# A change to a kernel

A Trainium2 kernel in Tile for eight cores. Each change is traced through the code before it is run; then its result is given, and at the end why.

## The inputs

From the reference program:

~~~python
D_MODEL = 1024
BATCH = 1
SEQ = 512
DEPTH = 2
GRID_W = 64
CTX_LEN = 256
Q_BLOCK = 128
ROPE_BASE = 10000.0
EPS = 1e-6
A_HEADS = 4
A_HD = 64
A_VD = 2 * A_HD
B_HEADS = 8
B_NOPE = 64
B_ROPE = 32
B_QK = B_NOPE + B_ROPE
B_VD = 64
B_QLORA = 384
B_KVLORA = 256
POOL_WINDOWS = (2, 4, 8, 16)
POOL_GROUP = 128
C_WIDTH = len(POOL_WINDOWS) * POOL_GROUP
D_WIDTH = 512
N_BRANCH = 4
BRANCH_W = 512
D_FF = 4 * D_MODEL
IN_SIZES = (2 * A_HEADS * A_HD, 2 * A_HEADS * A_HD, A_HEADS * A_VD,
            B_QLORA, B_KVLORA, B_ROPE,
            C_WIDTH,
            D_WIDTH, D_WIDTH, D_WIDTH,
            N_BRANCH * D_MODEL)
D_IN = sum(IN_SIZES)
kernel_name = 'hybrid_parallel_gated_diffusion_block'
_drawn_inputs = setup_float32
def setup_float32(seed: int = 0) -> dict:
    key = jax.random.key(0)
    ks = jax.random.split(key, 26)
    f32 = jnp.float32
    def nrm(k, shape, scale):
        return jax.random.normal(k, shape, f32) * scale
    def gain(k, shape, noise=0.05):
        return 1.0 + nrm(k, shape, noise)
    return {
        'x': nrm(ks[0], (BATCH, SEQ, D_MODEL), 1.0),
        'c': nrm(ks[1], (BATCH, D_MODEL), 1.0),
        'ctx': nrm(ks[2], (BATCH, CTX_LEN, D_MODEL), 1.0),
        'c_ctx': nrm(ks[3], (D_MODEL,), 1.0),
        'w_mod': nrm(ks[4], (DEPTH, D_MODEL, 6 * D_MODEL), D_MODEL ** -0.5),
        'b_mod': nrm(ks[5], (DEPTH, 6 * D_MODEL), 0.02),
        'g_norm1': gain(ks[6], (DEPTH, D_MODEL)),
        'g_norm2': gain(ks[7], (DEPTH, D_MODEL)),
        'w_in': nrm(ks[8], (DEPTH, D_MODEL, D_IN), D_MODEL ** -0.5),
        'gq_a': gain(ks[9], (DEPTH, A_HD)),
        'gk_a': gain(ks[10], (DEPTH, A_HD)),
        'lam_a': nrm(ks[11], (DEPTH, 4, A_HD), 0.1),
        'g_sub_a': gain(ks[12], (DEPTH, A_VD)),
        'g_cq': gain(ks[13], (DEPTH, B_QLORA)),
        'w_uq': nrm(ks[14], (DEPTH, B_QLORA, B_HEADS * B_QK), B_QLORA ** -0.5),
        'g_ckv': gain(ks[15], (DEPTH, B_KVLORA)),
        'w_ukv': nrm(ks[16], (DEPTH, B_KVLORA, B_HEADS * (B_NOPE + B_VD)), B_KVLORA ** -0.5),
        'gq_b': gain(ks[17], (DEPTH, B_QK)),
        'gk_b': gain(ks[18], (DEPTH, B_QK)),
        'w_pool': nrm(ks[19], (DEPTH, len(POOL_WINDOWS), POOL_GROUP, POOL_GROUP), POOL_GROUP ** -0.5),
        's_pool': gain(ks[20], (DEPTH, C_WIDTH), 0.1),
        'w_conv': nrm(ks[21], (DEPTH, 3, D_WIDTH), 3 ** -0.5),
        'w_branch': nrm(ks[22], (DEPTH, N_BRANCH, BRANCH_W, D_MODEL), BRANCH_W ** -0.5),
        'w_o': nrm(ks[23], (DEPTH, D_MODEL, D_MODEL), D_MODEL ** -0.5),
        'w_ff1': nrm(ks[24], (DEPTH, D_MODEL, D_FF), D_MODEL ** -0.5),
        'w_ff2': nrm(ks[25], (DEPTH, D_FF, D_MODEL), D_FF ** -0.5),
    }
def setup_float32(seed=0):
    import zlib
    import numpy as np
    out = dict(_drawn_inputs(seed))
    spreads = {}
    factors = {'gq_a': 8.0,
     'gk_a': 8.0,
     'lam_a': 3.855,
     'g_sub_a': 4.611,
     'g_cq': 8.0,
     'g_ckv': 8.0,
     'gq_b': 8.0,
     'gk_b': 8.0}
    for name, (base, spread) in spreads.items():
        noise = np.random.default_rng([zlib.crc32(name.encode()), seed]).standard_normal(out[name].shape)
        drawn = base * np.exp(spread * noise) if base else spread * noise
        out[name] = jnp.asarray(drawn.astype(out[name].dtype))
    for name, factor in factors.items():
        out[name] = (out[name] * factor).astype(out[name].dtype)
    return out
def setup_inputs():
    return {k: jnp.asarray(v).astype(jnp.bfloat16) for k, v in setup_float32(0).items()}
~~~

## The kernel

This version passes the check below. Parts that the changes do not touch are left out, as marked.

~~~python
import math
import numpy as np
import concourse.bass as bass
from concourse import mybir
from concourse.kernels.custom_comms import mesh
F32 = mybir.dt.float32
F16 = mybir.dt.float16
BF16 = mybir.dt.bfloat16
ACT = mybir.ActivationFunctionType
ALU = mybir.AluOpType
AX = mybir.AxisListType
G8 = [list(range(8))]
EPS = 1e-6
O_QA, O_KA, O_VA, O_CQ, O_CKV, O_KR, O_POOL, O_PB, O_PC, O_PX, O_G = (
# ... lines 15 to 70 left out
def kernel(tc, ins, outs):
    nc = tc.nc
    V, S, P, T = nc.vector, nc.scalar, nc.gpsimd, nc.tensor
# ... lines 74 to 79 left out
    with contextlib.ExitStack() as st:
        st.enter_context(tc.manual_schedule(engines={mybir.EngineType.SP, mybir.EngineType.Pool}))
# ... lines 82 to 90 left out
        def big(which=None):
            if which is None:
                which = order[0][turn[0] % len(order[0])]
                turn[0] += 1
            return pb.tile([128, 1024], F32, tag="p" + which, name="big")
        def tpt():
            return pt.tile([128, 1024], F16, tag="tp", name="tp")
        def tps():
            return pt.tile([128, 512], F32, tag="tp", name="tps")
        def kp(a):
            return a.rearrange("(k p) n -> p k n", p=128)
        def load_mod(l, W, eng, dep=None):
# ... lines 103 to 122 left out
        def load_qkv(l, W, eng, a, b, step=4):
# ... lines 124 to 139 left out
        def load_u(l, W, eng, dep=None):
# ... lines 141 to 185 left out
            w1 = ap.tile([128, 8, 512], BF16, tag="R13", name="wf1")
# ... lines 187 to 194 left out
        W, Wn = {}, {}
# ... lines 196 to 208 left out
        eps = cp.tile([128, 1], F32, name="eps")
# ... lines 210 to 222 left out
        def rstd_act(out, src, parts, g, scale, mid=None):
# ... lines 224 to 226 left out
        def mods_own(W):
            ps = tps()
            pv = ps[:, 0:24].rearrange("p (i c) -> p i c", i=6)
            for i in range(6):
                for k in range(8):
                    T.matmul(pv[:, i, :], lhsT=W["mod"][k // 4][:, k % 4, i * 128:(i + 1) * 128], rhs=cT[:, k, :], start=(k == 0), stop=(k == 7))
# ... lines 233 to 236 left out
            V.tensor_tensor(msum[:], mown[:], pvv[:, :, :, 1], ALU.add)
            V.tensor_tensor(mown[:], msum[:], W["bmod"][:].unsqueeze(2).to_broadcast([128, 6, 2]), ALU.add)
            return mown
        def mods_gather(l, W, mown):
            mg = ap.tile([128, 8, 12], F32, tag="mg%d" % l, name="mg")
            mesh.tile_mesh_allgather_device(tc, mg[:], mown[:].rearrange("p i b -> p (i b)"), "R p f -> S p R f", replica_groups=G8)
            mv = mg[:].rearrange("p r f -> p (r f)").rearrange("p (a k b) -> p a k b", a=6, b=2)
            AB = ap.tile([128, 2, 8, 2], F32, tag="AB%d" % l, name="AB")
            for z, i in ((0, 1), (1, 4)):
                tmp = sm.tile([128, 8, 2], F32, tag="ab_t", name="ab_t")
                V.tensor_scalar(tmp[:], mv[:, i], 1.0, None, ALU.add)
                V.tensor_tensor(AB[:, z], tmp[:], W["gn"][:, z, :].unsqueeze(2).to_broadcast([128, 8, 2]), ALU.mult)
            return mv, AB
        def gt_rep(mv, z):
# ... lines 251 to 253 left out
            P.tensor_scalar(rep[:, :, 0:64], mv[:, i, :, 0:1].to_broadcast([128, 8, 64]), sc, None, ALU.mult)
            P.tensor_scalar(rep[:, :, 64:96], mv[:, i, :, 1:2].to_broadcast([128, 8, 32]), sc, None, ALU.mult)
            return rep
        def gt_mm(rep, z, gt, tag):
            pg = big(tag)
            for k in range(8):
                T.matmul(pg[0:96, k * 128:(k + 1) * 128], lhsT=rep[:, k, :], rhs=ident[:], start=True, stop=True)
            S.copy(gt[:, z, 0:512], pg[0:96, 0:512])
            V.tensor_copy(gt[:, z, 512:1024], pg[0:96, 512:1024])
        def row_rstd(xh, nt):
# ... lines 264 to 266 left out
            for h, xp in enumerate(xh):
                w = xp.shape[-1]
                S.activation(scr[0:nt, o:o + w], xp, ACT.Square, scale=1024 ** -0.5, accum_out=ss[0:nt, h:h + 1])
                o += w
            sv = sm.tile([128, 1], F32, tag="ssv", name="ssv")
            if len(xh) == 2:
                V.tensor_tensor(sv[0:nt], ss[0:nt, 0:1], ss[0:nt, 1:2], ALU.add)
            else:
                V.tensor_scalar(sv[0:nt], ss[0:nt, 0:1], ss[0:nt, 1:2], ss[0:nt, 2:3], ALU.add, ALU.add)
# ... lines 276 to 278 left out
        def modulate16(xt, rstd, mv, AB, z, sh, nt, hT, hx=None, after=None):
            xn = t1_.tile([96, 1024], F16, tag="xn", name="xn")
            V.tensor_scalar(xn[0:nt, 0:512], xt[0:nt, 0:512], rstd, None, ALU.mult)
            S.activation(xn[0:nt, 512:1024], xt[0:nt, 512:1024], ACT.Copy, scale=rstd)
            tva = tpt()[:].rearrange("p (k c) -> p k c", k=8)
            tvb = tpt()[:].rearrange("p (k c) -> p k c", k=8)
            for k in range(8):
                tv = tva if k < 6 else tvb
                T.transpose(tv[:, k, 0:nt], xn[0:nt, k * 128:(k + 1) * 128], ident[0:nt, 0:nt])
            segs = [(0, 64, 0)] + ([(64, 96, 1)] if nt == 96 else [])
            for k in (6, 7):
                for a, b, c in segs:
                    S.activation(hT[:, k, a:b], tvb[:, k, a:b], ACT.Identity, scale=AB[:, z, k, c:c + 1], bias=mv[:, sh, k, c:c + 1])
            for g, k0, k1 in ((0, 0, 4), (1, 4, 6)):
                for a, b, c in segs:
# ... lines 294 to 296 left out
                    V.tensor_tensor(tw, tva[:, k0:k1, a:b], AB[:, z, k0:k1, c:c + 1].to_broadcast([128, k1 - k0, n]), ALU.mult)
                    V.tensor_tensor(hT[:, k0:k1, a:b], tw, mv[:, sh, k0:k1, c:c + 1].to_broadcast([128, k1 - k0, n]), ALU.add)
# ... lines 299 to 305 left out
        def gate_load(dst, dep):
            P.tensor_copy(dst, dep)
# ... lines 308 to 314 left out
        for l in range(2):
# ... lines 316 to 318 left out
            NT = 768 if L0 else 512
            ntile = 6 if L0 else 4
            nhl = 2 if L0 else 1
            mv, AB = mods[l]
            gb = W["gb"]
            ident96 = ident[0:96, 0:96]
# ... lines 325 to 327 left out
            if L0:
# ... lines 329 to 332 left out
                V.scalar_tensor_tensor(dlo[:], ident[0:96, 0:96], rs, dhi[:], ALU.mult, ALU.subtract)
                hLo = ap.tile([128, 8, 96], F16, tag="hLo", name="hLo")
                ph = big("C")
                pv = ph[:].rearrange("p (k c) -> p k c", k=8)
                for k in range(8):
                    T.matmul(pv[:, k, 0:96], lhsT=x0[:, k * 128:(k + 1) * 128], rhs=dhi[:], start=True, stop=False)
                    T.matmul(pv[:, k, 0:96], lhsT=x0[:, k * 128:(k + 1) * 128], rhs=dlo[:], start=False, stop=True)
                for k0 in (0, 4):
                    ks = slice(k0, k0 + 4)
                    t = tp_.tile([128, 4, 96], F32, tag="h0_t", name="h0_t")
                    for a, b, c in ((0, 64, 0), (64, 96, 1)):
                        n = b - a
                        V.tensor_tensor(t[:, :, a:b], pv[:, ks, a:b], AB[:, 0, ks, c:c + 1].to_broadcast([128, 4, n]), ALU.mult)
                        V.tensor_tensor(t[:, :, a:b], t[:, :, a:b], mv[:, 0, ks, c:c + 1].to_broadcast([128, 4, n]), ALU.add)
                    S.copy(hT[:, ks, :], t[:])
                    (P if k0 == 0 else V).tensor_tensor(hLo[:, ks, :], t[:], hT[:, ks, :], ALU.subtract)
                mesh.tile_mesh_allgather_device(tc, hg[:], hT[:].rearrange("p k c -> p (k c)"), "R p f -> S p R f", replica_groups=G8)
# ... lines 350 to 358 left out
            else:
# ... lines 360 to 362 left out
                mesh.tile_mesh_allgather_device(tc, hg[:], hx[:].rearrange("p k c -> p (k c)"), "R p f -> S p R f", replica_groups=G8)
# ... lines 364 to 367 left out
            P.tensor_tensor(C2[:], rope[:, 0:64].unsqueeze(1).to_broadcast([96, 2, 64]), gb2, ALU.mult)
            P.tensor_tensor(S2[:, :, 0:32], rope[:, 64:96].unsqueeze(1).to_broadcast([96, 2, 32]), gb2[:, :, 32:64], ALU.mult)
            P.tensor_tensor(S2[:, :, 32:64], rope[:, 96:128].unsqueeze(1).to_broadcast([96, 2, 32]), gb2[:, :, 0:32], ALU.mult)
            CB = ap.tile([96, 2, 32], F32, tag="CB", name="CB")
            SB = ap.tile([96, 2, 32], F32, tag="SB", name="SB")
            for z, o in ((0, 192), (1, 288)):
                P.tensor_tensor(CB[:, z], rope[:, 128:160], gb[:, o:o + 32], ALU.mult)
                P.tensor_tensor(SB[:, z, 0:16], rope[:, 160:176], gb[:, o + 16:o + 32], ALU.mult)
                P.tensor_tensor(SB[:, z, 16:32], rope[:, 176:192], gb[:, o:o + 16], ALU.mult)
            gnp = ap.tile([96, 64], F32, tag="gnp", name="gnp")
            P.tensor_tensor(gnp[:], gb[:, 128:192], gb[:, 224:288], ALU.mult)
            lp = ap.tile([128, 2, 64], F32, tag="lamp", name="lamp")
            ltv = W["lam"][:].rearrange("p (a b) -> p a b", a=4)
            P.tensor_tensor(lp[:], ltv[:, 0:4:2, :], ltv[:, 1:4:2, :], ALU.mult)
# ... lines 382 to 384 left out
            S.activation(le[:], ls[:], ACT.Exp)
            nlam = sm.tile([128, 1], F32, tag="nlam", name="nlam")
            V.tensor_tensor(nlam[:], le[:, 1:2], le[:, 0:1], ALU.subtract)
            V.tensor_scalar(nlam[:], nlam[:], -lam_init, None, ALU.add)
# ... lines 389 to 392 left out
            def own_proj(ps, a, b, lo):
                n = b - a
                for k in range(8):
                    T.matmul(ps[0:96, 0:n], lhsT=hT[:, k, :], rhs=wq[:, k, a:b], start=(k == 0), stop=(k == 7 and not lo))
                if lo:
                    for k in range(8):
                        T.matmul(ps[0:96, 0:n], lhsT=hLo[:, k, :], rhs=wq[:, k, a:b], start=False, stop=(k == 7))
            def colproj(ps, c0, c1, po=0):
                m = c1 - c0
                for k in range(8):
                    T.matmul(ps[po:po + m, 0:512], lhsT=w2[:, k, c0:c1], rhs=hgv[:, :, k, 0:64], start=(k == 0), stop=(k == 7))
                    if L0:
                        T.matmul(ps[po:po + m, 512:768], lhsT=w2[:, k, c0:c1], rhs=hgv[:, :, k, 64:96], start=(k == 0), stop=(k == 7))
            if L0:
                QA, KA, EA = 0, 96, 480
                QB, KB, EB = 0, 192, 576
            else:
                QA, KA, EA = 0, 32, 128
                QB, KB, EB = 0, 64, 256
            exsA = ap.tile([128, 8, EA], F16, tag="e1a", name="exsA")
            exsB = ap.tile([96, 8, EB], F16, tag="e1b", name="exsB")
            vs = ap.tile([96, 8, 256], F16, tag="vsh2", name="vs")
            vsv = vs[:].rearrange("p (h s) f -> p h s f", s=2)
            ptmp = ap.tile([96, 2048], F32, tag="e2b", name="ptmp")
            tt1, tt2 = ptmp[:, 0:1024], ptmp[:, 1024:2048]
            p1 = big("A")
            own_proj(p1[:, 0:512], O_CQ, O_CQ + 384, L0)
            own_proj(p1[:, 512:1024], O_CKV, O_CKV + 288, L0)
            p2 = big("B")
            own_proj(p2[:, 0:512], O_KA, O_KA + 512, L0)
            own_proj(p2[:, 512:1024], O_QA, O_QA + 512, L0)
            sqt = ap.tile([96, 1024], F32, tag="t6", name="sqt")
            ss3 = sm.tile([96, 3], F32, tag="ss3", name="ss3")
            for j, (a, b) in enumerate(((0, 384), (512, 768), (768, 800))):
                S.activation(sqt[:, a:b], p1[0:96, a:b], ACT.Square, scale=(b - a) ** -0.5, accum_out=ss3[:, j:j + 1])
            rs3 = sm.tile([96, 3], F32, tag="rs3", name="rs3")
            rstd_act(rs3[:], ss3[:], 96, 3, 1.0)
            lat16 = ap.tile([96, nhl, 640], F16, tag="mprod", name="lat16")
            if L0:
                latn = ap.tile([96, 640], F32, tag="qBg", name="latn")
                for (a, b, o, j) in ((0, 384, 0, 0), (512, 768, 384, 1)):
                    V.scalar_tensor_tensor(latn[:, o:o + b - a], p1[0:96, a:b], rs3[:, j:j + 1], gb[:, 320 + o:320 + o + b - a], ALU.mult, ALU.mult)
                    S.copy(lat16[:, 0, o:o + b - a], latn[:, o:o + b - a])
                    V.tensor_tensor(lat16[:, 1, o:o + b - a], latn[:, o:o + b - a], lat16[:, 0, o:o + b - a], ALU.subtract)
            else:
                for (a, b, o, j) in ((0, 384, 0, 0), (512, 768, 384, 1)):
                    V.scalar_tensor_tensor(lat16[:, 0, o:o + b - a], p1[0:96, a:b], rs3[:, j:j + 1], gb[:, 320 + o:320 + o + b - a], ALU.mult, ALU.mult)
            kB = ap.tile([96, 8, nhl, 96], F16, tag="kBms", name="kB")
            kr = sm.tile([96, 3, 32], F32, tag="kr", name="kr")
            V.scalar_tensor_tensor(kr[:, 0], p1[0:96, 768:800], rs3[:, 2:3], CB[:, 1], ALU.mult, ALU.mult)
            V.scalar_tensor_tensor(kr[:, 1, 0:16], p1[0:96, 784:800], rs3[:, 2:3], SB[:, 1, 0:16], ALU.mult, ALU.mult)
            V.scalar_tensor_tensor(kr[:, 1, 16:32], p1[0:96, 768:784], rs3[:, 2:3], SB[:, 1, 16:32], ALU.mult, ALU.mult)
            krt = sm.tile([96, 2, 32], F16, tag="krt", name="krt")
            P.tensor_tensor(kr[:, 2], kr[:, 0], kr[:, 1], ALU.add)
            P.tensor_copy(krt[:, 0], kr[:, 2])
            if L0:
# ... lines 449 to 456 stand in the diff
            p2v = p2[0:96, :].rearrange("p (z g d) -> p z g d", z=2, d=64)
            ssA16 = sm.tile([96, 16], F32, tag="ss16", name="ss16")
            V.reduce_sum(ssA16[:], sqt[:].rearrange("p (g d) -> p g d", d=64), AX.X)
            rsA16 = sm.tile([96, 16], F32, tag="rs16", name="rs16")
            rstd_act(rsA16[:], ssA16[:], 96, 16, 1.0 / 64)
            v1 = tt1.rearrange("p (z g d) -> p z g d", z=2, d=64)
            v2 = tt2.rearrange("p (z g d) -> p z g d", z=2, d=64)
# ... lines 464 to 566 stand in the diff
                r1 = tt2[:, 0:256].rearrange("p (h d) -> p h d", d=32)
                r2 = tt2[:, 256:512].rearrange("p (h d) -> p h d", d=32)
                for half in range(2):
                    src = pq[0:96, half * 512:half * 512 + 384].rearrange("p (g d) -> p g d", d=96)
                    hs = slice(half * 4, half * 4 + 4)
                    rb = rsB[:, half * 4:half * 4 + 4].unsqueeze(2).to_broadcast([96, 4, 64])
                    V.tensor_tensor(b1[:, hs] if L0 else qB[:, hs, 0, 0:64], src[:, :, 0:64], rb, ALU.mult)
                    if L0:
                        S.copy(qB[:, hs, 0, 0:64], b1[:, hs])
# ... lines 576 to 584 stand in the diff
                    V.tensor_tensor(r1, r1, r2, ALU.add)
# ... lines 586 to 606 stand in the diff
                    for j in range(4 * nhl):
                        T.transpose(tb[0:96, j * 96:(j + 1) * 96], kB[:, hp * 4 + j // nhl, j % nhl, :], ident96)
                    n = 2 * nhl * 96
                    src = tb[0:96, 0:2 * n].rearrange("p (j c) -> p j c", j=2)
                    dst = exsB[:, hp * 4:hp * 4 + 4, KB:KB + n].rearrange("p (j s) c -> p j s c", s=2)
# ... lines 612 to 617 stand in the diff
                        T.transpose(tb[0:96, j * 96:(j + 1) * 96], qB[:, hp * 4 + j // nhl, j % nhl, :], ident96)
                    src = tb[0:96, 0:4 * nhl * 96].rearrange("p (j a c) -> p j a c", j=2, a=2 * nhl)
                    dst = exsB[:, hp * 4:hp * 4 + 4, QB:QB + 2 * nhl * qb].rearrange("p (j s) (a c) -> p j s a c", s=2, c=qb)
                    for s_ in range(2):
                        cpy = V.tensor_copy if hp else S.copy
                        cpy(dst[:, :, s_, :, 0:32], src[:, :, :, 32 * s_:32 * s_ + 32])
                        if L0:
                            cpy(dst[:, :, s_, :, 32:48], src[:, :, :, 64 + 16 * s_:80 + 16 * s_])
                exB = ap.tile([96, 8, EB], F16, tag="e2b", name="exB")
                mesh.tile_mesh_alltoall_device(tc, exB[:], exsB[:], "R p S f -> S p R f", replica_groups=G8)
                uc = ap.tile([128, 774], F32, tag="uc", name="uc")
                V.memset(uc[64:128, :], 0.0)
# ... lines 630 to 637 stand in the diff
                    last = t in (3, 5)
                    o = py[0:64, t * 128:(t + 1) * 128]
                    dia = 0 if first else (2 if last else 1)
                    T.matmul(o, lhsT=d16[:, t, :], rhs=band[:, dia, :], start=True, stop=False)
                    if not first:
# ... lines 643 to 652 stand in the diff
                cac2 = ap.tile([128, 768], F32, tag="macc", name="cac2")
                for a, b, o in segs:
                    n = b - a
                    V.tensor_scalar(cacc[64:128, a:b], uc[64:128, o:o + n], wcf[64:128, 1:2], None, ALU.mult)
                    V.scalar_tensor_tensor(cac2[64:128, a:b], uc[64:128, o - 1:o - 1 + n], wcf[64:128, 0:1], cacc[64:128, a:b], ALU.mult, ALU.add)
                    V.scalar_tensor_tensor(cacc[64:128, a:b], uc[64:128, o + 1:o + 1 + n], wcf[64:128, 2:3], cac2[64:128, a:b], ALU.mult, ALU.add)
                V.tensor_tensor(ycp[64:128, :], cacc[64:128, 0:NT], pbp[64:128, 0:NT], ALU.mult)
                nA = 384 if L0 else 256
                yg = ap.tile([128, 8 * (NT + 2 * nA)], F16, tag="R34", name="yg")
# ... lines 662 to 673 stand in the diff
            mesh.tile_mesh_allgather_device(tc, ygc, ycp[:], "R p f -> S p R f", replica_groups=G8)
            load_f1(l, W, nc.sync)
            load_wo(l, W, nc.sync)
            qBg = ap.tile([96, 2, nhl, nA], F16, tag="qBg", name="qBg")
            qAg = ap.tile([128, nhl, nA], F16, tag="qAg", name="qAg")
            for m in range(nhl):
                cpy = P.tensor_copy if m else V.tensor_copy
                cpy(qAg[:, m, 0:256].rearrange("p (r i) -> p r i", i=32), exA[:, :, QA + m * 48:QA + m * 48 + 32])
                if L0:
                    cpy(qAg[:, m, 256:384].rearrange("p (r i) -> p r i", i=16), exA[:, :, QA + m * 48 + 32:QA + m * 48 + 48])
            for hh in range(2):
                cpy = P.tensor_copy if hh else V.tensor_copy
                for z in range(nhl):
                    o = QB + (hh * nhl + z) * qb
                    cpy(qBg[:, hh, z, 0:256].rearrange("p (r i) -> p r i", i=32), exB[:, :, o:o + 32])
                    if L0:
                        cpy(qBg[:, hh, z, 256:384].rearrange("p (r i) -> p r i", i=16), exB[:, :, o + 32:o + 48])
            macc = ap.tile([128, 768], F16, tag="macc", name="macc")
            ms = ap.tile([128, 8, nt], F16, tag="kBms", name="ms")
            msx = [(0, 512, 0, 64)] + ([(512, 768, 64, 96)] if L0 else [])
            def merge(n, first, last, tag):
                box = {}
                mms = []
                for a, b, ta, tb_ in msx:
                    if n < 2:
                        ygn, wbn = (ygA, W["bA"]) if n == 0 else (ygB, W["bB"])
                        for h in range(4):
                            if a == 0:
                                rhs = ygn[:, 2 * h:2 * h + 2, 0:256].rearrange("p s (r i) -> p r s i", i=32)
                            else:
                                rhs = ygn[:, 2 * h:2 * h + 2, 256:384].rearrange("p s (r i) -> p r s i", i=16)
                            mms.append((a, b, wbn[:, h, :], rhs, h == 0, h == 3))
                    else:
                        rows = slice(0, 64) if n == 2 else slice(64, 128)
                        for r in range(8):
                            mms.append((a, b, W["bC"][rows, r, :], ygc[rows, r, a:b], r == 0, r == 7))
                def mm(part):
                    if "pp" not in box:
                        box["pp"] = big(tag)
                    for a, b, w, rhs, st_, sp_ in part:
                        T.matmul(box["pp"][:, a:b], lhsT=w, rhs=rhs, start=st_, stop=sp_)
                def tail():
                    pp = box["pp"]
                    if first:
                        V.scalar_tensor_tensor(macc[:, 0:NT], th[:, n, :], 1.0, pp[:, 0:NT], ALU.add, ALU.mult)
                        return
                    mprod = ap.tile([128, 768], F16, tag="mprod", name="mprod")
                    V.scalar_tensor_tensor(mprod[:, 0:NT], th[:, n, :], 1.0, pp[:, 0:NT], ALU.add, ALU.mult)
                    if not last:
                        V.tensor_tensor(macc[:, 0:NT], macc[:, 0:NT], mprod[:, 0:NT], ALU.add)
                        return
                    for a, b, ta, tb_ in msx:
                        w = tb_ - ta
                        V.tensor_tensor(ms[:, :, ta:tb_], macc[:, a:b].rearrange("p (r i) -> p r i", i=w), mprod[:, a:b].rearrange("p (r i) -> p r i", i=w), ALU.add)
                return [(lambda part=mms[i:i + 4]: mm(part)) for i in range(0, len(mms), 4)] + [tail]
            def max_exp(ps, nk, scale, pout):
# ... lines 730 to 732 left out
                V.tensor_scalar(nb[:], mx[:], -scale, None, ALU.mult)
                sden = sm.tile([128, 1], F32, tag="sden", name="sden")
                S.activation(pout[:, 0:nk], ps[:, 0:nk], ACT.Exp, scale=scale, bias=nb[:], accum_out=sden[:])
# ... lines 736 to 745 left out
            def ptrans(pairs, nkt, dsts):
                step = 3 if nkt == 6 else 2
                for g, t0 in enumerate(range(0, nkt, step)):
                    tpp = tps()
                    for t in range(step):
                        for i, (pe, dg) in enumerate(pairs):
                            T.matmul(tpp[:, t * 128:(t + 1) * 128], lhsT=pe[:, (t0 + t) * 128:(t0 + t + 1) * 128], rhs=dg[:], start=(i == 0), stop=(i == len(pairs) - 1))
                    src = tpp[:, 0:step * 128].rearrange("p (t q) -> p t q", t=step)
                    if g == 0:
                        S.copy(dsts(t0, step), src)
# ... lines 756 to 758 left out
            def scoreA(co, a, m):
                ps = big()
                qs = slice(256, 384) if co else slice(a * 128, a * 128 + 128)
                for c0, c1, ka, kb in SEG[co]:
                    if L0:
                        for z in range(2):
                            kz = KA + (m * 2 + z) * 96
                            T.matmul(ps[:, c0:c1], lhsT=qAg[:, m, qs], rhs=exA[:, :, kz + ka:kz + kb].rearrange("p r (t i) -> p t r i", i=16), start=(z == 0), stop=(z == 1))
                    else:
                        rows = slice(m * 64, m * 64 + 64)
                        T.matmul(ps[:, c0:c1], lhsT=qAg[rows, 0, qs],
                                 rhs=exA[rows, :, KA + ka:KA + kb].rearrange("p r (t i) -> p t r i", i=16), start=True, stop=True)
# ... lines 771 to 773 left out
            def scoreB(co, a, hh):
                ps = big()
                qs = slice(256, 384) if co else slice(a * 128, a * 128 + 128)
                pairs = ((0, 0), (0, 1), (1, 0)) if L0 else ((0, 0),)
                for c0, c1, ka, kb in SEG[co]:
                    for i, (zq, zk) in enumerate(pairs):
                        kz = KB + (hh * nhl + zk) * 96
                        T.matmul(ps[:, c0:c1], lhsT=qBg[:, hh, zq, qs], rhs=exB[:, :, kz + ka:kz + kb].rearrange("p r (t i) -> p t r i", i=16), start=(i == 0), stop=(i == len(pairs) - 1))
# ... lines 782 to 784 left out
            PTA = ap.tile([128, 6, 256], F16, tag="x1", name="PTA")
            PTAc = ap.tile([128, 2, 128], F16, tag="PTAc", name="PTAc")
            PTB = ap.tile([128, 2, 6, 256], F16, tag="PTB", name="PTB")
            PTBc = ap.tile([128, 2, 2, 128], F16, tag="qAx", name="PTBc")
            yB = ap.tile([128, nA], F16, tag="yB", name="yB")
            yA = ap.tile([128, nA], F16, tag="yA", name="yA")
            def pv(po, rows, cols, PTx, PTc):
                for t in range(6):
                    T.matmul(po[rows, 0:256], lhsT=vd[:, t, cols], rhs=PTx[:, t, :], start=(t == 0), stop=(t == 5))
                if L0:
                    for t in range(2):
                        T.matmul(po[rows, 256:384], lhsT=vd[:, 4 + t, cols], rhs=PTc[:, t, :], start=(t == 0), stop=(t == 1))
            eA = {}
            def endA1():
                po = tps()
# ... lines 800 to 803 left out
                S.copy(yAu[:, 0:nA], po[:, 0:nA])
                eA["po"] = yAu
                eA["sq"] = sqA
            def endA2():
                po = tps()
                T.matmul(po[:, 0:nA], lhsT=ones[:], rhs=eA["sq"][:, 0:nA], start=True, stop=True)
                rA = ap.tile([128, 2, 384], F32, tag="uc", name="rA")
                S.activation(rA[:, 0, 0:nA], po[:, 0:nA], ACT.Ln, scale=1.0 / 128, bias=eps[:])
                S.activation(rA[:, 1, 0:nA], rA[:, 0, 0:nA], ACT.Exp, scale=-0.5)
                eA["r"] = rA
            def endA3():
                V.scalar_tensor_tensor(yA[:], eA["po"][:, 0:nA], gsub[:], eA["r"][:, 1, 0:nA], ALU.mult, ALU.mult)
                mesh.tile_mesh_allgather_device(tc, ygA, yA[:], "R p f -> S p R f", replica_groups=G8)
            def endB(hh):
                po = tps()
                rows = slice(hh * 64, hh * 64 + 64)
                pv(po, rows, slice(128 + hh * 64, 192 + hh * 64), PTB[:, hh], PTBc[:, hh])
                S.copy(yB[rows, :], po[rows, 0:nA])
                if hh == 1:
                    mesh.tile_mesh_allgather_device(tc, ygB, yB[:], "R p f -> S p R f", replica_groups=G8)
            def dA(co, a):
                return (lambda t0, n: PTAc[:, t0:t0 + n]) if co else (lambda t0, n: PTA[:, t0:t0 + n, a * 128:(a + 1) * 128])
            def dB(co, a, hh):
                return (lambda t0, n: PTBc[:, hh, t0:t0 + n]) if co else (lambda t0, n: PTB[:, hh, t0:t0 + n, a * 128:(a + 1) * 128])
            cos = [(False, 0), (False, 1)] + ([(True, 0)] if L0 else [])
            tiles = [("A", co, a, m) for co, a in cos for m in range(2)] + [("B", co, a, hh) for hh in range(2) for co, a in cos]
# ... lines 830 to 832 left out
            def gt0():
                gt_mm(reps[0], 0, gt, "C")
                reps.append(gt_rep(mv, 1))
            fill = merge(2, True, False, "C") + merge(3, False, False, "C") + [gt0]
            fillA = merge(0, False, False, "C")
            nB = len([t for t in tiles if t[0] == "B"])
# ... lines 839 to 841 left out
            with tc.manual_schedule(engines={mybir.EngineType.PE, mybir.EngineType.Activation, mybir.EngineType.DVE, mybir.EngineType.Pool, mybir.EngineType.SP}):
                for i in range(n_t + 2):
                    if soon:
                        soon.pop(0)()
                    if i < n_t:
                        kind, co, a, x = tiles[i]
                        sc[i] = scoreA(co, a, x) if kind == "A" else scoreB(co, a, x)
                    if 1 <= i <= n_t:
                        kind, co, a, x = tiles[i - 1]
                        dgs[i - 1] = diag(sc[i - 1][1], x if kind == "A" else 0)
                    if i >= 2:
                        kind, co, a, x = tiles[i - 2]
                        nkt = 2 if co else 6
                        if kind == "A":
# ... lines 856 to 877 left out
                gt_mm(reps[1], 1, gt, "B")
                for f in merge(1, False, True, "A"):
                    f()
            mr = ap.tile([128, 8, nt], F16, tag="qBmr", name="mr")
            mesh.tile_mesh_alltoall_device(tc, mr[:], ms[:], "R p S f -> S p R f", replica_groups=G8)
# ... lines 883 to 888 left out
            x1 = ap.tile([96, 1024], F32, tag="x1", name="x1")
            xin = x0 if L0 else xres
            for half in range(2):
# ... lines 892 to 907 left out
            aT = ap.tile([128, 4, NT], F16, tag="t6", name="aT")
# ... lines 909 to 945 left out
                fr = ap.tile([nt, 8, w], F16, tag=("e2a", "e2b", "PTB")[ci], name="frt")
# ... lines 947 to 972 left out
                    ob = ap.tile([64, w], BF16, tag=("uc", "macc", "mprod")[ci], name="ob")
# ... lines 974 to 983 left out
~~~

## The check

Each version is built for the chip and then run in the instruction-level simulator with its race detector on. The run must end, and the outputs must be finite and agree with the reference within bounds. A version can fail by a data race, a semaphore race, a deadlock, NaN or inf, wrong values, a read of memory that it has not written, or a refusal by the build. The simulator fills memory that was never written with NaN and refuses most reads of bytes that still belong to an earlier tile. Tile gives a tile its slot at its first write; tiles of one tag take their slots in the order in which the code first writes them, while other ready work may be reordered; a deadlock over slots is found when the kernel is built. The race detector takes semaphore waits and drains, with what follows from them, as order. Queue order serves between TensorE's matmuls and transposes, except in the row-tile case below; on another engine it does not order a compute instruction's write after an earlier compute instruction's read, whatever the distance. It also counts as data races, when nothing orders them, two engines on one PSUM bank and 32-partition quadrant, reads included; two matmuls from different row tiles of one tiling mode into one bank and quadrant; and two Pool instructions in which different Q7 cores both read or both write the same 16 partitions, the cores being counted from each operand's start partition. A wait on an engine's compute instruction covers its earlier compute instructions. Most reads of SBUF or PSUM bytes last written under another tensor's name are refused, padding included.

## Change 1, to the kernel above

~~~diff
--- before.py
+++ after.py
@@ -449,8 +449,6 @@
                 P.tensor_tensor(krt[:, 1], kr[:, 2], krt[:, 0], ALU.subtract)
             for z in range(nhl):
                 P.tensor_copy(kB[:, :, z, 64:96], krt[:, z:z + 1, :].to_broadcast([96, 8, 32]))
-            pu = big("C")
-            colproj(pu, 0, 128)
             def sq_a():
                 S.activation(sqt[:], p2[0:96, :], ACT.Square)
             sq_a()
@@ -464,103 +462,116 @@
             V.tensor_tensor(v1, p2v, C2[:].unsqueeze(2).to_broadcast([96, 2, 8, 64]), ALU.mult)
             V.tensor_tensor(v2[:, :, :, 0:32], p2v[:, :, :, 32:64], S2[:, :, 0:32].unsqueeze(2).to_broadcast([96, 2, 8, 32]), ALU.mult)
             V.tensor_tensor(v2[:, :, :, 32:64], p2v[:, :, :, 0:32], S2[:, :, 32:64].unsqueeze(2).to_broadcast([96, 2, 8, 32]), ALU.mult)
-            latT = ap.tile([128, 5 * nhl, 96], F16, tag="latT", name="latT")
-            tl = tpt()
-            for z in range(nhl):
-                for i in range(5):
-                    j = z * 5 + i
-                    T.transpose(tl[:, j * 96:(j + 1) * 96], lat16[:, z, i * 128:(i + 1) * 128], ident96)
-            S.copy(latT[:], tl[:, 0:5 * nhl * 96].rearrange("p (j c) -> p j c", c=96))
-            p3 = tps()
-            own_proj(p3, O_VA, O_VA + 512, False)
-            pv3 = p3[0:96, 0:512].rearrange("p (h d) -> p h d", d=128)
-            pq = big("A")
-            for half in range(2):
+            with tc.manual_schedule(engines={mybir.EngineType.PE, mybir.EngineType.Activation, mybir.EngineType.DVE}):
+                latT = ap.tile([128, 5 * nhl, 96], F16, tag="latT", name="latT")
+                tl = tpt()
                 for z in range(nhl):
-                    for k in range(3):
-                        T.matmul(pq[0:96, half * 512:half * 512 + 384], lhsT=latT[:, z * 5 + k, :], rhs=W["uq"][:, k, half * 384:(half + 1) * 384],
-                                 start=(z == 0 and k == 0), stop=(z == nhl - 1 and k == 2))
-            u16 = ap.tile([128, NT], F16, tag="yB", name="u16")
-            S.copy(u16[:], pu[:, 0:NT])
-            S.copy(vsv[:, :, 0, 0:128], pv3)
-            P.tensor_copy(vsv[:, :, 1, 0:128], vsv[:, :, 0, 0:128])
-            rsb = rsA16[:].unsqueeze(2).to_broadcast([96, 16, 64])
-            w1_ = tt1.rearrange("p (g d) -> p g d", d=64)
-            w2_ = tt2.rearrange("p (g d) -> p g d", d=64)
-            V.tensor_tensor(tt1, tt1, tt2, ALU.add)
-            kqA = ap.tile([96, 2048 if L0 else 1024], F16, tag="x1", name="kqA")
-            if L0:
-                kA = kqA[:, 0:2048].rearrange("p (g z a d) -> p g z a d", g=8, z=2, a=2)
-                qA = ap.tile([96, 8, 2, 64], F16, tag="qAx", name="qAx")
-                V.tensor_tensor(w2_, w1_, rsb, ALU.mult)
-                kv_ = w2_[:, 0:8].unsqueeze(2).to_broadcast([96, 8, 2, 64])
-                S.copy(kA[:, :, 0], kv_)
-                S.copy(qA[:, :, 0], w2_[:, 8:16])
-                V.tensor_tensor(kA[:, :, 1], kv_, kA[:, :, 0], ALU.subtract)
-                V.tensor_tensor(qA[:, :, 1], w2_[:, 8:16], qA[:, :, 0], ALU.subtract)
-            else:
-                V.tensor_tensor(kqA[:].rearrange("p (g d) -> p g d", d=64), w1_, rsb, ALU.mult)
-            n = 384 if L0 else 96
-            for hp in range(2):
-                tk = tpt()
-                for hh in range(2):
-                    h = hp * 2 + hh
-                    if L0:
-                        for m in range(2):
-                            for z in range(2):
-                                j = hh * 384 + (m * 2 + z) * 96
-                                T.transpose(tk[:, j:j + 96], kA[:, 2 * h + m, z].rearrange("p a d -> p (a d)"), ident96)
-                    else:
-                        T.transpose(tk[:, hh * 96:hh * 96 + 96], kqA[:, h * 128:(h + 1) * 128], ident96)
-                for hh in range(2):
-                    h = hp * 2 + hh
-                    dst, sr = exsA[:, 2 * h:2 * h + 2, KA:KA + n], tk[:, hh * n:(hh + 1) * n].unsqueeze(1).to_broadcast([128, 2, n])
-                    if hp:
-                        V.tensor_copy(dst, sr)
-                    else:
-                        S.copy(dst, sr)
-            tq = tpt()
-            if L0:
-                for g in range(8):
-                    T.transpose(tq[:, g * 96:(g + 1) * 96], qA[:, g].rearrange("p a d -> p (a d)"), ident96)
-                tqv = tq[:, 0:768].rearrange("p (h m c) -> p h m c", h=4, m=2)
-                for m in range(2):
-                    qd = exsA[:, :, QA + 48 * m:QA + 48 * m + 48].rearrange("p (h s) c -> p h s c", s=2)
-                    S.copy(qd[:, :, :, 0:32], tqv[:, :, m, 0:64].rearrange("p h (s c) -> p h s c", s=2))
-                    S.copy(qd[:, :, :, 32:48], tqv[:, :, m, 64:96].rearrange("p h (s c) -> p h s c", s=2))
-            else:
-                for h in range(4):
-                    T.transpose(tq[:, h * 96:(h + 1) * 96], kqA[:, 512 + h * 128:512 + (h + 1) * 128], ident96)
-                tqv = tq[:, 0:384].rearrange("p (h c) -> p h c", h=4)[:, :, 0:64].rearrange("p h (s c) -> p h s c", s=2)
-                V.tensor_copy(exsA[:, :, QA:QA + 32].rearrange("p (h s) c -> p h s c", s=2), tqv)
-            exA = ap.tile([128, 8, EA], F16, tag="e2a", name="exA")
-            mesh.tile_mesh_alltoall_device(tc, exA[:], exsA[:], "R p S f -> S p R f", replica_groups=G8)
-            pk = big("B")
-            ukv = W["ukv"][:].rearrange("p k (h d) -> p k h d", d=128)
-            for z in range(nhl):
+                    for i in range(5):
+                        j = z * 5 + i
+                        T.transpose(tl[:, j * 96:(j + 1) * 96], lat16[:, z, i * 128:(i + 1) * 128], ident96)
+                S.copy(latT[:], tl[:, 0:5 * nhl * 96].rearrange("p (j c) -> p j c", c=96))
+                p3 = tps()
+                own_proj(p3, O_VA, O_VA + 512, False)
+                pv3 = p3[0:96, 0:512].rearrange("p (h d) -> p h d", d=128)
+                pq = big("A")
+                for half in range(2):
+                    for z in range(nhl):
+                        for k in range(3):
+                            T.matmul(pq[0:96, half * 512:half * 512 + 384], lhsT=latT[:, z * 5 + k, :], rhs=W["uq"][:, k, half * 384:(half + 1) * 384],
+                                     start=(z == 0 and k == 0), stop=(z == nhl - 1 and k == 2))
+                S.copy(vsv[:, :, 0, 0:128], pv3)
+                P.tensor_copy(vsv[:, :, 1, 0:128], vsv[:, :, 0, 0:128])
+                pk = big("B")
+                ukv = W["ukv"][:].rearrange("p k (h d) -> p k h d", d=128)
+                for z in range(nhl):
+                    for k in range(2):
+                        T.matmul(pk[0:96, 0:512], lhsT=latT[:, z * 5 + 3 + k, :], rhs=ukv[:, k, :, 0:64], start=(z == 0 and k == 0), stop=(z == nhl - 1 and k == 1))
                 for k in range(2):
-                    T.matmul(pk[0:96, 0:512], lhsT=latT[:, z * 5 + 3 + k, :], rhs=ukv[:, k, :, 0:64], start=(z == 0 and k == 0), stop=(z == nhl - 1 and k == 1))
-            for k in range(2):
-                T.matmul(pk[0:96, 512:1024], lhsT=latT[:, 3 + k, :], rhs=ukv[:, k, :, 64:128], start=(k == 0), stop=(k == 1))
-            pc_ = big("C")
-            colproj(pc_, 128, 256)
-            with tc.manual_schedule(engines={mybir.EngineType.Activation, mybir.EngineType.DVE}):
+                    T.matmul(pk[0:96, 512:1024], lhsT=latT[:, 3 + k, :], rhs=ukv[:, k, :, 64:128], start=(k == 0), stop=(k == 1))
+                pu = big("C")
+                colproj(pu, 0, 128)
+                rsb = rsA16[:].unsqueeze(2).to_broadcast([96, 16, 64])
+                w1_ = tt1.rearrange("p (g d) -> p g d", d=64)
+                w2_ = tt2.rearrange("p (g d) -> p g d", d=64)
+                V.tensor_tensor(tt1, tt1, tt2, ALU.add)
+                kqA = ap.tile([96, 2048 if L0 else 1024], F16, tag="x1", name="kqA")
+                if L0:
+                    kA = kqA[:, 0:2048].rearrange("p (g z a d) -> p g z a d", g=8, z=2, a=2)
+                    qA = ap.tile([96, 8, 2, 64], F16, tag="qAx", name="qAx")
+                    V.tensor_tensor(w2_, w1_, rsb, ALU.mult)
+                    kv_ = w2_[:, 0:8].unsqueeze(2).to_broadcast([96, 8, 2, 64])
+                    S.copy(kA[:, :, 0], kv_)
+                    S.copy(qA[:, :, 0], w2_[:, 8:16])
+                else:
+                    V.tensor_tensor(kqA[:].rearrange("p (g d) -> p g d", d=64), w1_, rsb, ALU.mult)
                 pqv = pq[0:96, :].rearrange("p (z c) -> p z c", z=2)[:, :, 0:384]
                 sqq = ap.tile([96, 1280], F32, tag="t6", name="sqq")
                 S.activation(sqq[:, 0:768].rearrange("p (z c) -> p z c", z=2), pqv, ACT.Square)
                 S.activation(sqq[:, 768:1280], pk[0:96, 0:512], ACT.Square)
-                S.copy(vsv[:, :, 0, 128:256], pk[0:96, 512:1024].rearrange("p (h d) -> p h d", d=128))
-                P.tensor_copy(vsv[:, :, 1, 128:256], vsv[:, :, 0, 128:256])
                 ssB = sm.tile([96, 24], F32, tag="ssB", name="ssB")
                 sqh = sqq[:, 0:768].rearrange("p (h d) -> p h d", d=96)
+                if L0:
+                    V.tensor_tensor(kA[:, :, 1], kv_, kA[:, :, 0], ALU.subtract)
+                    V.tensor_tensor(qA[:, :, 1], w2_[:, 8:16], qA[:, :, 0], ALU.subtract)
                 V.reduce_sum(ssB[:, 0:8], sqh[:, :, 0:64], AX.X)
                 V.reduce_sum(ssB[:, 16:24], sqh[:, :, 64:96], AX.X)
                 V.reduce_sum(ssB[:, 8:16], sqq[:, 768:1280].rearrange("p (h d) -> p h d", d=64), AX.X)
+                u16 = ap.tile([128, NT], F16, tag="yB", name="u16")
+                S.copy(u16[:], pu[:, 0:NT])
+                S.copy(vsv[:, :, 0, 128:256], pk[0:96, 512:1024].rearrange("p (h d) -> p h d", d=128))
+                P.tensor_copy(vsv[:, :, 1, 128:256], vsv[:, :, 0, 128:256])
                 rsB = sm.tile([96, 24], F32, tag="rsB", name="rsB")
                 lnB = sm.tile([96, 24], F32, tag="lnB", name="lnB")
-                S.activation(lnB[:, 0:16], ssB[:, 0:16], ACT.Ln, scale=1.0 / 64, bias=eps[0:96])
-                S.activation(lnB[:, 16:24], ssB[:, 16:24], ACT.Ln, scale=1.0 / 32, bias=eps[0:96])
-                S.activation(rsB[:], lnB[:], ACT.Exp, scale=-0.5)
+                def rstdB():
+                    S.activation(lnB[:, 0:16], ssB[:, 0:16], ACT.Ln, scale=1.0 / 64, bias=eps[0:96])
+                    S.activation(lnB[:, 16:24], ssB[:, 16:24], ACT.Ln, scale=1.0 / 32, bias=eps[0:96])
+                    S.activation(rsB[:], lnB[:], ACT.Exp, scale=-0.5)
+                if not L0:
+                    rstdB()
+                n = 384 if L0 else 96
+                for hp in range(2):
+                    tk = tpt()
+                    for hh in range(2):
+                        h = hp * 2 + hh
+                        if L0:
+                            for m in range(2):
+                                for z in range(2):
+                                    j = hh * 384 + (m * 2 + z) * 96
+                                    T.transpose(tk[:, j:j + 96], kA[:, 2 * h + m, z].rearrange("p a d -> p (a d)"), ident96)
+                        else:
+                            T.transpose(tk[:, hh * 96:hh * 96 + 96], kqA[:, h * 128:(h + 1) * 128], ident96)
+                    for hh in range(2):
+                        h = hp * 2 + hh
+                        dst, sr = exsA[:, 2 * h:2 * h + 2, KA:KA + n], tk[:, hh * n:(hh + 1) * n].unsqueeze(1).to_broadcast([128, 2, n])
+                        if hp:
+                            V.tensor_copy(dst, sr)
+                        else:
+                            S.copy(dst, sr)
+                    if L0 and hp == 0:
+                        rstdB()
+                tq = tpt()
+                if L0:
+                    for g in range(8):
+                        T.transpose(tq[:, g * 96:(g + 1) * 96], qA[:, g].rearrange("p a d -> p (a d)"), ident96)
+                    tqv = tq[:, 0:768].rearrange("p (h m c) -> p h m c", h=4, m=2)
+                    for m in range(2):
+                        qd = exsA[:, :, QA + 48 * m:QA + 48 * m + 48].rearrange("p (h s) c -> p h s c", s=2)
+                        S.copy(qd[:, :, :, 0:32], tqv[:, :, m, 0:64].rearrange("p h (s c) -> p h s c", s=2))
+                        S.copy(qd[:, :, :, 32:48], tqv[:, :, m, 64:96].rearrange("p h (s c) -> p h s c", s=2))
+                else:
+                    for h in range(4):
+                        T.transpose(tq[:, h * 96:(h + 1) * 96], kqA[:, 512 + h * 128:512 + (h + 1) * 128], ident96)
+                    tqv = tq[:, 0:384].rearrange("p (h c) -> p h c", h=4)[:, :, 0:64].rearrange("p h (s c) -> p h s c", s=2)
+                    V.tensor_copy(exsA[:, :, QA:QA + 32].rearrange("p (h s) c -> p h s c", s=2), tqv)
+                exA = ap.tile([128, 8, EA], F16, tag="e2a", name="exA")
+                mesh.tile_mesh_alltoall_device(tc, exA[:], exsA[:], "R p S f -> S p R f", replica_groups=G8)
+                vd = ap.tile([128, 6, 256], F16, tag="vd", name="vd")
+                mesh.tile_mesh_alltoall_device(tc, vd[:], vs[:], "R (t p) S f -> S (R p) t f", sizes={"p": 16, "t": 6}, replica_groups=G8)
+                pc_ = big("C")
+                colproj(pc_, 128, 256)
+                pd = tps()
+                for t in range(ntile):
+                    T.matmul(pd[:, t * 64:(t + 1) * 64], lhsT=u16[:, t * 128:(t + 1) * 128], rhs=W["pool"][:], start=True, stop=True)
                 qB = ap.tile([96, 8, nhl, 96], F16, tag="qBmr", name="qB")
                 b1 = tt1[:, 0:512].rearrange("p (h d) -> p h d", d=64)
                 b2 = tt1[:, 512:1024].rearrange("p (h d) -> p h d", d=64)
@@ -576,9 +587,16 @@
                     V.tensor_tensor(r1[:, hs], src[:, :, 64:96], CB[:, 0:1].to_broadcast([96, 4, 32]), ALU.mult)
                     V.tensor_tensor(r2[:, hs, 0:16], src[:, :, 80:96], SB[:, 0:1, 0:16].to_broadcast([96, 4, 16]), ALU.mult)
                     V.tensor_tensor(r2[:, hs, 16:32], src[:, :, 64:80], SB[:, 0:1, 16:32].to_broadcast([96, 4, 16]), ALU.mult)
+                pcs = ap.tile([128, 768], F32, tag="macc", name="pcs")
+                S.copy(pcs[64:128, 0:NT], pc_[0:64, 0:NT])
                 V.tensor_tensor(b2, pk[0:96, 0:512].rearrange("p (g d) -> p g d", d=64), rsB[:, 8:16].unsqueeze(2).to_broadcast([96, 8, 64]), ALU.mult)
                 rrb = rsB[:, 16:24].unsqueeze(2).to_broadcast([96, 8, 32])
                 gnb = gnp[:].unsqueeze(1).to_broadcast([96, 8, 64])
+                pbp = big("A")
+                colproj(pbp, 256, 320, 64)
+                uc = ap.tile([128, 774], F32, tag="uc", name="uc")
+                P.memset(uc[64:128, :], 0.0)
+                segs = [(0, 512, 1)] + ([(512, 768, 515)] if L0 else [])
                 if L0:
                     V.tensor_tensor(b2, b2, gnb, ALU.mult)
                     S.copy(kB[:, :, 0, 0:64], b2)
@@ -586,21 +604,18 @@
                     V.tensor_tensor(r2, r1, rrb, ALU.mult)
                     V.tensor_tensor(kB[:, :, 1, 0:64], b2, kB[:, :, 0, 0:64], ALU.subtract)
                     S.copy(qB[:, :, 0, 64:96], r2)
-                    V.tensor_tensor(qB[:, :, 1, 0:64], b1, qB[:, :, 0, 0:64], ALU.subtract)
-                    V.tensor_tensor(qB[:, :, 1, 64:96], r2, qB[:, :, 0, 64:96], ALU.subtract)
                 else:
                     V.tensor_tensor(kB[:, :, 0, 0:64], b2, gnb, ALU.mult)
                     V.tensor_tensor(r1, r1, r2, ALU.add)
                     V.tensor_tensor(qB[:, :, 0, 64:96], r1, rrb, ALU.mult)
-                pd = tps()
-                for t in range(ntile):
-                    T.matmul(pd[:, t * 64:(t + 1) * 64], lhsT=u16[:, t * 128:(t + 1) * 128], rhs=W["pool"][:], start=True, stop=True)
+                for a, b, o in segs:
+                    V.tensor_tensor(uc[64:128, o:o + b - a], pcs[64:128, a:b], pc_[64:128, a:b], ALU.mult)
+                if L0:
+                    V.tensor_tensor(qB[:, :, 1, 0:64], b1, qB[:, :, 0, 0:64], ALU.subtract)
+                    V.tensor_tensor(qB[:, :, 1, 64:96], r2, qB[:, :, 0, 64:96], ALU.subtract)
                 d16 = ap.tile([128, ntile, 64], F16, tag="d16", name="d16")
                 S.copy(d16[:], pd[:, 0:ntile * 64].rearrange("p (t c) -> p t c", c=64))
-                vd = ap.tile([128, 6, 256], F16, tag="vd", name="vd")
-                mesh.tile_mesh_alltoall_device(tc, vd[:], vs[:], "R (t p) S f -> S (R p) t f", sizes={"p": 16, "t": 6}, replica_groups=G8)
-                pcs = ap.tile([128, 768], F32, tag="macc", name="pcs")
-                S.copy(pcs[64:128, 0:NT], pc_[0:64, 0:NT])
+                S.preload_act_table_set("exp_and_others")
                 qb = 48 if L0 else 32
                 for hp in range(2):
                     tb = tpt()
@@ -612,6 +627,12 @@
                     cpy = V.tensor_copy if hp else S.copy
                     cpy(dst[:, :, 0], src)
                     cpy(dst[:, :, 1], src)
+                th = ap.tile([128, 4, NT], F16, tag="t6", name="th")
+                def gate(n, tag):
+                    pg = big(tag)
+                    colproj(pg, 320 + 128 * n, 448 + 128 * n)
+                    return lambda: S.activation(th[:, n, :], pg[:, 0:NT], ACT.Tanh, scale=0.5)
+                g2 = gate(2, "C")
                 for hp in range(2):
                     tb = tpt()
                     for j in range(4 * nhl):
@@ -630,8 +651,7 @@
                 segs = [(0, 512, 1)] + ([(512, 768, 515)] if L0 else [])
                 for a, b, o in segs:
                     V.tensor_tensor(uc[64:128, o:o + b - a], pcs[64:128, a:b], pc_[64:128, a:b], ALU.mult)
-                pbp = big("A")
-                colproj(pbp, 256, 320, 64)
+                g2()
                 py = big("B")
                 for t in range(ntile):
                     first = t in (0, 4)
@@ -643,10 +663,12 @@
                         T.matmul(o, lhsT=d16[:, t - 1, :], rhs=band[:, 3, :], start=False, stop=last)
                     if not last:
                         T.matmul(o, lhsT=d16[:, t + 1, :], rhs=band[:, 4, :], start=False, stop=True)
+                g3 = gate(3, "C")
                 ycp = ap.tile([128, NT], F16, tag="ycp", name="ycp")
                 spf = sm.tile([64, 1], F32, tag="spf", name="spf")
                 V.tensor_copy(spf[:], W["spool"][:])
                 S.activation(ycp[0:64, :], py[0:64, 0:NT], ACT.Copy, scale=spf[:])
+                g3()
                 wcf = sm.tile([128, 3], F32, tag="wcf", name="wcf")
                 V.tensor_copy(wcf[64:128], W["conv"][64:128])
                 cacc = ap.tile([128, 768], F32, tag="mprod", name="cacc")
@@ -662,12 +684,9 @@
                 ygc = yg[:, 0:8 * NT].rearrange("p (r f) -> p r f", r=8)
                 ygA = yg[:, 8 * NT:8 * (NT + nA)].rearrange("p (r f) -> p r f", r=8)
                 ygB = yg[:, 8 * (NT + nA):8 * (NT + 2 * nA)].rearrange("p (r f) -> p r f", r=8)
+                gate(0, "B")()
+                gate(1, "C")()
                 load_f2(l, W, nc.sync)
-                th = ap.tile([128, 4, NT], F16, tag="t6", name="th")
-                for n, tag in ((2, "C"), (3, "B"), (0, "C"), (1, "C")):
-                    pg = big(tag)
-                    colproj(pg, 320 + 128 * n, 448 + 128 * n)
-                    S.activation(th[:, n, :], pg[:, 0:NT], ACT.Tanh, scale=0.5)
             tc.keep_in_program_order(S.preload_act_table_set("natural_log_exp_and_others"))
             turn[0] = 0
             order[0] = "AB"
~~~

### Trace

1. Hunks in order.
 - H1: drops the early `pu = big("C")` and its `colproj(pu, 0, 128)` (PSUM tag pC).
 - H2: opens `manual_schedule` for PE, Activation and DVE from `latT` on. It reorders latT, p3, pq, pk, pu, kqA, sqq, rsB, the exsA transposes, both exchanges (exA, vd), pc_ and pd (tags pA, pB, pC, tp, t6, yB, x1).
 - H3: moves `pcs` (macc), `pbp = big("A")`, `uc` with `P.memset`, and `segs` ahead of the `if L0`.
 - H4: adds `uc` products from `pcs` and `pc_`, moves the low parts of qB later, deletes the old pd, vd and pcs sites, adds `S.preload_act_table_set`.
 - H5: allocates `th` (t6) early, defines `gate(n, tag)`, calls `g2 = gate(2, "C")` between the two transpose loops.
 - H6: replaces the old pbp lines with `g2()`.
 - H7: adds `g3 = gate(3, "C")` and `g3()`.
 - H8: issues `gate(0, "B")()` and `gate(1, "C")()`, and deletes the old th loop.

2. PSUM slots. A `big` tile is 128 x 1024 F32, 4096 bytes per partition, two banks. Tags pA, pB and pC with one buffer each take six banks; a `tp` tile is 2048 bytes, one bank. The Trainium skill's PSUM page gives eight banks of 2 KiB per partition. Two buffers per big tag would need twelve banks, so each big tag has exactly one slot, and at most two banks remain for tp. The pool line itself is left out, but the bank count settles the number.

3. Tag pC in new code order: pu, pc_, pg of gate 2, pg of gate 3, pg of gate 1. Before pu comes `ph` in layer 0, whose printed readers precede. Does pu free up for pc_? Its reader `S.copy(u16[:], pu[:, 0:NT])` stands on ACT ahead of the exsA copies, and `colproj(pc_, 128, 256)` follows the tq transposes on PE. That copy waits for pu's matmuls and earlier ACT work, so pc_ gets its slot.

4. Tags pA and pB. pq takes pA after p1, whose readers (`sqt` squares, latn, kr) stand before the block. pk takes pB after p2, read by `sq_a()` and the v1 and v2 products, also before the block. pbp takes pA after pq; the last readers of pq are the `src` products on DVE in the half loop. The first of these needs rsB from `rstdB()`, and in layer 0 that stands on ACT after the hp=0 copies of tk, whose transposes are ahead of pbp on PE. The chain runs forward.

5. Tag tp with two slots: tl, p3, tk0, tk1, tq, pd, then tb tiles. Enough for tk0 is tl's copy, for tk1 also p3's `vsv` copy, for tq also tk0's `S.copy`, for pd also tk1's `V.tensor_copy`, for the first tb also tq's copies, for the second also `S.copy(d16[:], ...)`. Each release stands ahead, on its engine, of anything that needs the new tile. d16 is before the tb copies on ACT, and nothing before it waits on tb. Closed.

6. Moved reads. `kA[:, :, 1]` is written before its transposes; `qB[:, :, 1]` is written in H4 before the second tb loop reads it; `pcs[64:128]` is written by ACT from `pc_[0:64]` before the H4 product; `P.memset` on `uc` is an SBUF write, legal for Pool. The product of `pc_[64:128]` and pcs has one PSUM input, as VectorE allows.

7. Did H4's products replace the older ones? After the exB exchange, old lines 628 and 629 are `uc = ap.tile([128, 774], F32, tag="uc", name="uc")` and `V.memset(uc[64:128, :], 0.0)`; no hunk removes them. H6 lists as context, without a minus, `segs = [(0, 512, 1)] + ...` and `V.tensor_tensor(uc[64:128, o:o + b - a], pcs[64:128, a:b], pc_[64:128, a:b], ALU.mult)`. The header offsets agree: H5 maps old 612 to 627 and adds six lines, so old 630 becomes 651, as H6 says. Nothing between was deleted. The second set of products is live, and it reads `pc_`.

8. What does that do to pC? `g2 = gate(2, "C")` runs `pg = big(tag)` and at once `colproj(pg, 576, 704)`, so pg's first write precedes, in code, the second read of `pc_`. The release of pc_ depends on all its accessors, the second products included. With one pC slot, the first matmul of gate 2 waits for those products on DVE.

9. Can DVE reach them first? DVE is in program order here. Ahead of the second products stand the second tb loop's `cpy = V.tensor_copy if hp else S.copy` copies, for hp = 1, from `src = tb[0:96, ...]`. In layer 0, nhl = 2: that tb is filled by 8 transposes of qB on PE. These come after gate 2's matmuls in the code, and PE is in the same `manual_schedule` set, so it keeps that order.

10. The cycle, layer 0: gate 2's first matmul (PE) waits for the release of pc_. That waits for the second products (a,b,o = 0,512,1 and 512,768,515) on DVE. These stand behind the hp=1 qB copies, which wait for the transposes, which stand behind gate 2's matmul. Layer 1 repeats it with nhl = 1 and one segment.

11. Could an escape exist? Another pC slot is excluded by step 2. Reordering is excluded by the manual schedule on both engines. The second `uc` tile gives no way out: its memset needs only the first tile's finished products, or a second slot, and its position on DVE is the same. Overwriting pc_ early is not possible, as the slot is held until its readers end. The deadlock therefore holds on every schedule.

12. Remaining places. `g2()` writes `th` in t6 after sqq's last readers, the reduce sums, which are earlier on DVE. py takes pB after pk's last reader, the b2 product. g3 takes pC after `g2()` on ACT, which stands ahead of the ycp activation. gate 0 takes pB after py's read, gate 1 pC after `g3()`. These run forward.

13. Weighing: the only fault found is the cycle over the single pC slot, certain rather than possible, and met when the schedule is formed at the build, before any simulated value. The forecast is a deadlock over slots, caused by the left-over second read of `pc_` behind `gate(2, "C")`.

Verdict before the run: it deadlocks (chance of passing: 3 in 100).

### Result

The version deadlocked.

~~~text
concourse.bass_interp.DeadlockException: Deadlock detected!
Tile wf1_846 (needed by I-847, InstDMACopy from kernel.py::188) is waiting for a slot of tag 'R13' of pool 'a' (bufs=1); all of that tag's slots are held by wph2_303.
Tile big_695 (needed by I-696, InstMatmult from kernel.py::403) is waiting for a slot of tag 'pC' of pool 'pbig' (bufs=1); all of that tag's slots are held by big_602.
Tile big_882 (needed by I-883, InstMatmult from kernel.py::785) is waiting for a slot of tag 'pA' of pool 'pbig' (bufs=1); all of that tag's slots are held by big_640.
If the tiles on a line above must be live at the same time, raise bufs= for their tag or give some of them another tag.
Core 0, ins I-697, InstMatmult from kernel.py::405 deadlocked waiting for instruction I-696, InstMatmult from kernel.py::403 to start in instruction I-697
Core 0, ins I-698, InstMatmult from kernel.py::403 deadlocked waiting for instruction I-696, InstMatmult from kernel.py::403 to start in instruction I-698
Core 0, ins I-698, InstMatmult from kernel.py::403 deadlocked waiting for instruction I-697, InstMatmult from kernel.py::405 to start in instruction I-698
Core 0, ins I-699, InstMatmult from kernel.py::405 deadlocked waiting for instruction I-698, InstMatmult from kernel.py::403 to start in instruction I-699
Core 0, ins I-699, InstMatmult from kernel.py::405 deadlocked waiting for instruction I-697, InstMatmult from kernel.py::405 to start in instruction I-699
Core 0, ins I-700, InstMatmult from kernel.py::403 deadlocked waiting for instruction I-699, InstMatmult from kernel.py::405 to start in instruction I-700
Core 0, ins I-700, InstMatmult from kernel.py::403 deadlocked waiting for instruction I-698, InstMatmult from kernel.py::403 to start in instruction I-700
Core 0, ins I-701, InstMatmult from kernel.py::405 deadlocked waiting for instruction I-699, InstMatmult from kernel.py::405 to start in instruction I-701
[cut]
~~~

## Trying a fix

Steps 7 to 10 found it: `big_695` is gate 2's `pg`, waiting at I-696 for tag `pC`; its holder `big_602` is `pc_`. The cut message's `pA` and `R13` lines are likely consequences. The repair removes the stale second `uc` block, since H3 and H4 already supply it.

~~~diff
--- before.py
+++ after.py
@@ -647,9 +647,4 @@
                 exB = ap.tile([96, 8, EB], F16, tag="e2b", name="exB")
                 mesh.tile_mesh_alltoall_device(tc, exB[:], exsB[:], "R p S f -> S p R f", replica_groups=G8)
-                uc = ap.tile([128, 774], F32, tag="uc", name="uc")
-                V.memset(uc[64:128, :], 0.0)
-                segs = [(0, 512, 1)] + ([(512, 768, 515)] if L0 else [])
-                for a, b, o in segs:
-                    V.tensor_tensor(uc[64:128, o:o + b - a], pcs[64:128, a:b], pc_[64:128, a:b], ALU.mult)
                 g2()
                 py = big("B")
~~~

The last reads of `pc_` are now the `pcs` copy and H4's products, all ahead of `gate(2, "C")`, so `pC` is released without the second `tb` loop. The convolution reads the first `uc`, whose zeros and products are complete. A risk the deadlock hid is `P.memset(uc[64:128, :], 0.0)`: its Q7 cores count from partition 64, unlike the printed Pool instructions that start at 0. A race there is possible but less likely than a pass. Chance of passing: 80 in 100.

The patched version passed the check.

The run confirms that without the second `uc` block the slot cycle is gone and values, races and written reads pass; the patched version was not run on a chip. The patch cures the fault and gives up no part of the change: H4's earlier products remain. Calling `gate(2, "C")` after the old products would also break the cycle, but would give up its early issue. The feared race on `P.memset` was not reported.

## Why change 1 failed

The rule comes from the code and the build's message: a one-slot tag takes a new tile only after the last access of the old one, so no such access may wait, by its own inputs or through its engine's order, for the new tile's first write or for work held behind that write. In the kernel before the change, gate 2's tile was first written after the `uc` products in the code, and PE was outside the manual schedule there.

On a chip. The build stops while the instructions are being ordered, so no program exists and nothing reaches a chip.

The trace in hindsight. The forecast was right, by the true cause. Steps 7 to 10 decided it: the undeleted products are found, gate 2 is seen to issue at once, and the PE and DVE orders close the loop. Step 1 slips: it says that H3 moves `uc` and `segs`, but H3 adds a second copy of them and the old lines stay, as step 7 then finds.

The message settles step 2: bufs=1 for `pbig`, which had been inferred from the bank count because the pool line is left out. Step 5 took two `tp` slots, which no printed line shows; the message lists no wait on `tp`, and the patched version builds. Step 10's claim for layer 1 was not tested on its own.

To carry over. When a change moves the first write of a one-slot tag's tile earlier under a manual schedule, list every remaining access to the tag's previous tile, copies left in unchanged context lines included. Check that none needs, itself or through work ahead of it on an engine kept in order, the new tile's first write or an instruction held behind that write.
